# Rescheduling of the mean-square reduction and the scalar, vector and tensor queues in the plain opening tiles of the gate/up phase

A Trainium2 kernel in raw Bass, reviewed for correctness before it was run.

## The reference

~~~python
import jax, jax.numpy as jnp
from jax import lax
import numpy as np
D_MODEL = 1024
BATCH = 1
SEQ = 512
DEPTH = 2
DEC_BATCH = 1
DEC_SEQ = 64
PAST_LEN = 256
CHUNK = 64
EPS = 1e-6
ROPE_THETA = 10000.0
D_FF = 2816
NEG = -1e30
MLP_CHUNK = 128
A_GROUPS = 4
A_GDIM = 64
A_WIDTH = A_GROUPS * A_GDIM
B_HEADS = 8
B_KV_HEADS = 2
B_HEAD_DIM = 64
B_GROUP = B_HEADS // B_KV_HEADS
B_Q = B_HEADS * B_HEAD_DIM
B_KV = B_KV_HEADS * B_HEAD_DIM
WINDOW = 128
C_HEADS = 4
C_Q_LORA = 384
C_KV_LORA = 128
C_NOPE = 64
C_ROPE = 32
C_V = 64
MLA_Q_BLOCK = 128
SPLIT_SIZES = (A_WIDTH, A_WIDTH, B_Q, B_KV, B_KV, C_Q_LORA, C_KV_LORA, C_ROPE)
D_IN = sum(SPLIT_SIZES)
D_MIX = A_WIDTH + B_Q + C_HEADS * C_V
kernel_name = "hymba_chunk_stream_encoder_step"
def rmsnorm(x, g):
    xf = x.astype(jnp.float32)
    y = xf * lax.rsqrt(jnp.mean(xf * xf, axis=-1, keepdims=True) + EPS)
    return (y * g.astype(jnp.float32)).astype(x.dtype)
def rope(x, pos):
    d = x.shape[-1]
    half = d // 2
    inv = ROPE_THETA ** (-2.0 * jnp.arange(half, dtype=jnp.float32) / d)
    ang = pos.astype(jnp.float32)[:, None] * inv[None, :]
    cos = jnp.cos(ang)[:, None, :]
    sin = jnp.sin(ang)[:, None, :]
    xf = x.astype(jnp.float32)
    x1, x2 = xf[..., :half], xf[..., half:]
    return jnp.concatenate([x1 * cos - x2 * sin, x2 * cos + x1 * sin], axis=-1).astype(x.dtype)
def ffn_half(x, g, wg, wu, wd):
    h = rmsnorm(x, g)
    return x + 0.5 * ((jax.nn.silu(h @ wg) * (h @ wu)) @ wd)
def split_proj(z):
    offs = [int(o) for o in np.cumsum(SPLIT_SIZES)[:-1]]
    return jnp.split(z, offs, axis=-1)
def chunk_mask(n):
    i = jnp.arange(n)
    return (i[None, :] // CHUNK) <= (i[:, None] // CHUNK)
def chunk_mlp_prompt(u, v, ws, bs):
    B, S, _ = v.shape
    n = S // MLP_CHUNK
    w = jnp.where(chunk_mask(MLP_CHUNK)[None], ws, 0.0).astype(v.dtype)
    vb = v.reshape(B, n, MLP_CHUNK, A_GROUPS, A_GDIM)
    mixed = jnp.einsum('gij,bnjgc->bnigc', w, vb) + bs.T[None, None, :, :, None]
    return u * mixed.reshape(B, S, A_WIDTH)
def chunk_mlp_sample(u, v, ws, bs):
    B, T, _ = v.shape
    w = jnp.where(chunk_mask(T)[None], ws[:, :T, :T], 0.0).astype(v.dtype)
    vb = v.reshape(B, T, A_GROUPS, A_GDIM)
    mixed = jnp.einsum('gij,bjgc->bigc', w, vb) + bs[:, :T].T[None, :, :, None]
    return u * mixed.reshape(B, T, A_WIDTH)
def attend_sinks(q, k, v, sink, valid):
    s = jnp.einsum('...qhgd,...khd->...hgqk', q, k).astype(jnp.float32) * (B_HEAD_DIM ** -0.5)
    if valid is not None:
        s = jnp.where(valid, s, NEG)
    sk = sink.astype(jnp.float32).reshape(B_KV_HEADS, B_GROUP)[:, :, None, None]
    m = jnp.maximum(jnp.max(s, axis=-1, keepdims=True), sk)
    p = jnp.exp(s - m)
    den = jnp.sum(p, axis=-1, keepdims=True) + jnp.exp(sk - m)
    return jnp.einsum('...hgqk,...khd->...qhgd', (p / den).astype(v.dtype), v)
def swa_prompt(q, k, v, sink):
    B, S = q.shape[:2]
    n = S // CHUNK
    wc = WINDOW // CHUNK
    qb = q.reshape(B, n, CHUNK, B_KV_HEADS, B_GROUP, B_HEAD_DIM)
    pad = ((0, 0), (wc * CHUNK, 0), (0, 0), (0, 0))
    kp = jnp.pad(k, pad).reshape(B, n + wc, CHUNK, B_KV_HEADS, B_HEAD_DIM)
    vp = jnp.pad(v, pad).reshape(B, n + wc, CHUNK, B_KV_HEADS, B_HEAD_DIM)
    kb = jnp.concatenate([kp[:, j:j + n] for j in range(wc + 1)], axis=2)
    vb = jnp.concatenate([vp[:, j:j + n] for j in range(wc + 1)], axis=2)
    kpos = (jnp.arange(n)[:, None] - wc) * CHUNK + jnp.arange((wc + 1) * CHUNK)[None, :]
    valid = (kpos >= 0)[None, :, None, None, None, :]
    o = attend_sinks(qb, kb, vb, sink, valid)
    return o.reshape(B, S, B_Q)
def swa_sample(q, k, v, ck, cv, sink):
    B, T = q.shape[:2]
    qb = q.reshape(B, T, B_KV_HEADS, B_GROUP, B_HEAD_DIM)
    kk = jnp.concatenate([ck, k], axis=1)
    vv = jnp.concatenate([cv, v], axis=1)
    return attend_sinks(qb, kk, vv, sink, None).reshape(B, T, B_Q)
def mla_attend(q_lat, q_pe, ckv, kpe, mask):
    s = (jnp.einsum('...qhr,...kr->...hqk', q_lat, ckv)
         + jnp.einsum('...qhp,...kp->...hqk', q_pe, kpe)).astype(jnp.float32) * ((C_NOPE + C_ROPE) ** -0.5)
    if mask is not None:
        s = jnp.where(mask, s, NEG)
    p = jax.nn.softmax(s, axis=-1).astype(ckv.dtype)
    return jnp.einsum('...hqk,...kr->...qhr', p, ckv)
def mla_prompt(q_lat, q_pe, ckv, kpe):
    B, S, H, R = q_lat.shape
    nb = S // MLA_Q_BLOCK
    kchunk = jnp.arange(S) // CHUNK
    def blk(args):
        i, ql, qp = args
        qchunk = (i * MLA_Q_BLOCK + jnp.arange(MLA_Q_BLOCK)) // CHUNK
        mask = (kchunk[None, :] <= qchunk[:, None])[None, None]
        return mla_attend(ql, qp, ckv, kpe, mask)
    def to_blocks(t):
        return jnp.swapaxes(t.reshape((B, nb, MLA_Q_BLOCK) + t.shape[2:]), 0, 1)
    o = lax.map(blk, (jnp.arange(nb), to_blocks(q_lat), to_blocks(q_pe)))
    return jnp.swapaxes(o, 0, 1).reshape(B, S, H, R)
def token_mix(z, pos, ws, bs, sink, g_q, w_uq, w_uk, w_uv, g_kv, cache):
    B, T = z.shape[:2]
    u, va, q, k, vb, cq, ckv_raw, kpe_raw = split_proj(z)
    q = rope(q.reshape(B, T, B_HEADS, B_HEAD_DIM), pos)
    k = rope(k.reshape(B, T, B_KV_HEADS, B_HEAD_DIM), pos)
    vb = vb.reshape(B, T, B_KV_HEADS, B_HEAD_DIM)
    qc = (rmsnorm(cq, g_q) @ w_uq).reshape(B, T, C_HEADS, C_NOPE + C_ROPE)
    q_nope, q_pe = qc[..., :C_NOPE], rope(qc[..., C_NOPE:], pos)
    q_lat = jnp.einsum('bthn,hrn->bthr', q_nope, w_uk)
    ckv = rmsnorm(ckv_raw, g_kv)
    kpe = rope(kpe_raw[:, :, None, :], pos)[:, :, 0, :]
    if cache is None:
        a = chunk_mlp_prompt(u, va, ws, bs)
        b = swa_prompt(q, k, vb, sink)
        c_lat = mla_prompt(q_lat, q_pe, ckv, kpe)
        w = min(WINDOW, T)
        state = (k[:, T - w:], vb[:, T - w:], ckv, kpe)
    else:
        ck, cv, cckv, ckpe = cache
        a = chunk_mlp_sample(u, va, ws, bs)
        b = swa_sample(q, k, vb, ck, cv, sink)
        c_lat = mla_attend(q_lat, q_pe, jnp.concatenate([cckv, ckv], axis=1),
                           jnp.concatenate([ckpe, kpe], axis=1), None)
        state = (k, vb, ckv, kpe, va)
    c = jnp.einsum('bthr,hrv->bthv', c_lat, w_uv).reshape(B, T, C_HEADS * C_V)
    return jnp.concatenate([a, b, c], axis=-1), state
def layer(h, pos, cache, n1, w1g, w1u, w1d, nm, w_in, ws, bs, sink, g_q, w_uq, w_uk, w_uv, g_kv,
          w_out, n2, w2g, w2u, w2d):
    h = ffn_half(h, n1, w1g, w1u, w1d)
    z = rmsnorm(h, nm) @ w_in
    m, st = token_mix(z, pos, ws, bs, sink, g_q, w_uq, w_uk, w_uv, g_kv, cache)
    h = h + m @ w_out
    h = ffn_half(h, n2, w2g, w2u, w2d)
    return h, st
def setup_inputs(seed: int = 0) -> dict:
    key = jax.random.key(seed)
    ks = iter(jax.random.split(key, 32))
    def nrm(shape, scale):
        return jax.random.normal(next(ks), shape, jnp.float32) * scale
    def gain(shape):
        return 1.0 + nrm(shape, 0.02)
    swa_c = min(WINDOW, PAST_LEN)
    return {
        "x_prompt": nrm((BATCH, SEQ, D_MODEL), 1.0),
        "x_sample": nrm((DEC_BATCH, DEC_SEQ, D_MODEL), 1.0),
        "cache_swa_k": nrm((DEPTH, DEC_BATCH, swa_c, B_KV_HEADS, B_HEAD_DIM), 1.0),
        "cache_swa_v": nrm((DEPTH, DEC_BATCH, swa_c, B_KV_HEADS, B_HEAD_DIM), 1.0),
        "cache_mla_ckv": nrm((DEPTH, DEC_BATCH, PAST_LEN, C_KV_LORA), 1.0),
        "cache_mla_kpe": nrm((DEPTH, DEC_BATCH, PAST_LEN, C_ROPE), 1.0),
        "norm_ffn1": gain((DEPTH, D_MODEL)),
        "w1_gate": nrm((DEPTH, D_MODEL, D_FF), D_MODEL ** -0.5),
        "w1_up": nrm((DEPTH, D_MODEL, D_FF), D_MODEL ** -0.5),
        "w1_down": nrm((DEPTH, D_FF, D_MODEL), D_FF ** -0.5),
        "norm_mix": gain((DEPTH, D_MODEL)),
        "w_in": nrm((DEPTH, D_MODEL, D_IN), D_MODEL ** -0.5),
        "cm_w_s": nrm((DEPTH, A_GROUPS, MLP_CHUNK, MLP_CHUNK), MLP_CHUNK ** -0.5),
        "cm_b": 1.0 + nrm((DEPTH, A_GROUPS, MLP_CHUNK), 0.1),
        "swa_sink": nrm((DEPTH, B_HEADS), 0.5),
        "mla_norm_q": gain((DEPTH, C_Q_LORA)),
        "mla_w_uq": nrm((DEPTH, C_Q_LORA, C_HEADS * (C_NOPE + C_ROPE)), C_Q_LORA ** -0.5),
        "mla_w_uk": nrm((DEPTH, C_HEADS, C_KV_LORA, C_NOPE), C_KV_LORA ** -0.5),
        "mla_w_uv": nrm((DEPTH, C_HEADS, C_KV_LORA, C_V), C_KV_LORA ** -0.5),
        "mla_norm_kv": gain((DEPTH, C_KV_LORA)),
        "w_out": nrm((DEPTH, D_MIX, D_MODEL), D_MIX ** -0.5),
        "norm_ffn2": gain((DEPTH, D_MODEL)),
        "w2_gate": nrm((DEPTH, D_MODEL, D_FF), D_MODEL ** -0.5),
        "w2_up": nrm((DEPTH, D_MODEL, D_FF), D_MODEL ** -0.5),
        "w2_down": nrm((DEPTH, D_FF, D_MODEL), D_FF ** -0.5),
        "norm_final": gain((D_MODEL,)),
    }
def reference(x_prompt, x_sample, cache_swa_k, cache_swa_v, cache_mla_ckv, cache_mla_kpe,
              norm_ffn1, w1_gate, w1_up, w1_down, norm_mix, w_in, cm_w_s, cm_b, swa_sink,
              mla_norm_q, mla_w_uq, mla_w_uk, mla_w_uv, mla_norm_kv, w_out,
              norm_ffn2, w2_gate, w2_up, w2_down, norm_final):
    S = x_prompt.shape[1]
    T = x_sample.shape[1]
    past = cache_mla_ckv.shape[2]
    pos_p = jnp.arange(S, dtype=jnp.int32)
    pos_s = past + jnp.arange(T, dtype=jnp.int32)
    hp, hs = x_prompt, x_sample
    st_p, st_s = [], []
    for l in range(DEPTH):
        wts = (norm_ffn1[l], w1_gate[l], w1_up[l], w1_down[l], norm_mix[l], w_in[l],
               cm_w_s[l], cm_b[l], swa_sink[l], mla_norm_q[l], mla_w_uq[l], mla_w_uk[l],
               mla_w_uv[l], mla_norm_kv[l], w_out[l], norm_ffn2[l], w2_gate[l], w2_up[l], w2_down[l])
        hp, sp = layer(hp, pos_p, None, *wts)
        hs, ss = layer(hs, pos_s, (cache_swa_k[l], cache_swa_v[l], cache_mla_ckv[l], cache_mla_kpe[l]), *wts)
        st_p.append(sp)
        st_s.append(ss)
    y_prompt = rmsnorm(hp, norm_final)
    y_sample = rmsnorm(hs, norm_final)
    swa_k_prompt = jnp.stack([s[0] for s in st_p])
    swa_v_prompt = jnp.stack([s[1] for s in st_p])
    mla_ckv_prompt = jnp.stack([s[2] for s in st_p])
    mla_kpe_prompt = jnp.stack([s[3] for s in st_p])
    swa_k_sample = jnp.stack([s[0] for s in st_s])
    swa_v_sample = jnp.stack([s[1] for s in st_s])
    mla_ckv_sample = jnp.stack([s[2] for s in st_s])
    mla_kpe_sample = jnp.stack([s[3] for s in st_s])
    chunkmlp_v_sample = jnp.stack([s[4] for s in st_s])
    return (y_prompt, y_sample, swa_k_prompt, swa_v_prompt, mla_ckv_prompt, mla_kpe_prompt,
            swa_k_sample, swa_v_sample, mla_ckv_sample, mla_kpe_sample, chunkmlp_v_sample)
_drawn_inputs = setup_inputs
def setup_inputs(seed=0):
    import zlib
    import numpy as np
    out = dict(_drawn_inputs(seed))
    spreads = {}
    factors = {'norm_ffn1': 4.591,
     'swa_sink': 64.0,
     'mla_norm_q': 8.0,
     'mla_norm_kv': 2.875,
     'norm_ffn2': 5.832,
     'norm_final': 7.832,
     'cache_swa_k': 4.142,
     'cache_swa_v': 3.46,
     'cache_mla_ckv': 6.667,
     'cache_mla_kpe': 8.0,
     'cm_b': 4.206}
    for name, (base, spread) in spreads.items():
        noise = np.random.default_rng([zlib.crc32(name.encode()), seed]).standard_normal(out[name].shape)
        drawn = base * np.exp(spread * noise) if base else spread * noise
        out[name] = __import__('jax').numpy.asarray(drawn.astype(out[name].dtype))
    for name, factor in factors.items():
        out[name] = (out[name] * factor).astype(out[name].dtype)
    return out
~~~

## The kernel before

This version passed the check below.

Parts that the change does not touch are left out, as marked.

~~~python
from contextlib import ExitStack
import concourse.bass as bass
import numpy as np
from concourse import mybir
F32 = mybir.dt.float32
F32R = mybir.dt.float32r
ACT = mybir.ActivationFunctionType
ALU = mybir.AluOpType
AX_X = mybir.AxisListType.X
P = 128
D_MODEL, D_FF, DEPTH = 1024, 2816, 2
SEQ, DEC = 512, 64
NT = SEQ + DEC
HALF = NT // 2
THIRD_T = NT // 3
KD = D_MODEL // P
KF = D_FF // P
CHUNK = 64
EPS = 1e-6
A_WIDTH, A_GROUPS, A_GDIM = 256, 4, 64
B_HEADS, B_KV_HEADS, B_DIM = 8, 2, 64
B_GROUP = B_HEADS // B_KV_HEADS
C_HEADS, C_Q, C_KV, C_NOPE, C_ROPE, C_V = 4, 384, 128, 64, 32, 64
KQ = C_Q // P
WINDOW, PAST = 128, 256
B_SCALE = float(B_DIM) ** -0.5
C_SCALE = float(C_NOPE + C_ROPE) ** -0.5
NEG = -1e30
COL_U, COL_VA, COL_Q, COL_K = 0, 256, 512, 1024
COL_V, COL_CQ, COL_CKV, COL_KPE = 1152, 1280, 1664, 1792
ROW_B, ROW_C = A_WIDTH, A_WIDTH + B_HEADS * B_DIM
TILES = [(t * P, min(P, NT - t * P)) for t in range(5)]
RAW, RING = 2, 4
SLOT = 8 * P
WIN = ["k", "v", "q0", "q1", "q2", "q3", "va0", "va1", "u0", "u1", "ckv", "cq0", "cq1", "cq2", "kpe", "qn"]
DOWN_SLOTS = 2 * KD
F1D = 0
ZIN = F1D + DOWN_SLOTS
AB = ZIN + len(WIN)
CC = AB + 6
F2D = CC + 2
SLOTS = F2D + DOWN_SLOTS
KEY_SLOT = ZIN + WIN.index("kpe")
assert all(x % RING == 0 for x in (F1D, ZIN, AB, F2D, SLOTS))
MP = KF // 2
SETS = 2 * MP
KP = KD // 2
PHASE = 7 * SETS
A11, A12, S1, S2, S3, S4, A22 = range(7)
B11, B21, B22, T1, T2, T3, T4 = range(7)
ALONE, FIRST, SECOND, THIRD = range(4)
DOWN_ORDER = [16, 17, 18, 19] + list(range(7)) + [20, 21, 15]
DOWN_K = 7
NP = len(DOWN_ORDER)
BLOCK_K = 7
EVEN_K, ODD_K = slice(BLOCK_K, BLOCK_K + KD, 2), slice(BLOCK_K + 1, BLOCK_K + KD, 2)
DOWN_PAIR = [0, 1, 3, 2, 2, 2, 2, 3]
H_PARTS = 8
def down_first(n):
    return (15, 15, 0, 0)[n] if n < 4 else (0, 15)[n % 2]
def down_tile_of(n):
    return n % 2 if n < 4 else n // 2
def down_unit(g, j):
    return ((0 if g % 2 else 4) + j) % 8
def down_set(ph, g):
    return 4 * ph + g
def seat(p):
    return p % 2 if p < 2 else 1 - p % 2
PRODUCTS = {A11: (B11, ALONE, None), A12: (B21, FIRST, 0), S1: (T1, SECOND, 0), S2: (T2, FIRST, 1),
            S3: (T3, SECOND, 1), S4: (B22, THIRD, 0), A22: (T4, THIRD, 1)}
C11, C12, C21, C22, U2, U4, U3, P1 = range(8)
FOLD_ORDER = [(0, 1), (2, 3), (4, 5), (6, 7), (0, 2), (4, 6), (0, 4)]
FOLDS = len(FOLD_ORDER)
def squared(layer, w):
    return w == 0 or layer + 1 == DEPTH
def plain_before(layer, w):
    return 2 * layer + w
def set_number(layer, w, i, b):
    return layer * (2 * SETS) + (w * SETS + b) + 2 * i
def slot_dmas(s):
    if AB + 2 <= s < CC:
        return 2
    if ZIN <= s < AB:
        return {"q": 2, "kpe": 1 + KQ, "qn": KQ}.get(WIN[s - ZIN][:1] if WIN[s - ZIN][0] == "q" and WIN[s - ZIN] != "qn" else WIN[s - ZIN], 1)
    return 1
def slot_size(s):
    if F1D <= s < ZIN or F2D <= s < SLOTS:
        return DOWN_K * P
    if ZIN <= s < AB:
        return {"kpe": KD * C_ROPE + KQ * P, "qn": 2 * KQ * P}.get(WIN[s - ZIN], SLOT)
    return SLOT
def raw_from(s):
    return P if F1D <= s < ZIN or F2D <= s < SLOTS else 0
RAW_PER_LAYER = [sum(slot_dmas(s) for s in range(SLOTS) if s % RAW == r) for r in range(RAW)]
def raw_goal(layer, s, ahead):
    n = sum(slot_dmas(x) for x in range(s % RAW, s % SLOTS + 1, RAW))
    return (layer + s // SLOTS) * (16 * RAW_PER_LAYER[s % RAW]) + 16 * n + ahead * (16 // RAW)
MSLOTS = WIN + ["A0", "A1", "B0", "B1", "B2", "B3", "C0", "C1"]
UNITS = 2 * len(TILES)
MLA_TILES = [1, 3, 4, 2, 0]
PLAN = """z:k@0 w:q0 d:q2 sumx@1 w:q1 d:q3 sw:k z:v@2 w:q2 d:va0 rot:k z:q0@1 tw@0 z:q1@2 w:q3 d:va1 sw:q1 rot:q1
# ... lines 102 to 111 left out
MIX = [t.partition("@")[0] for t in PLAN]
PAIRS = {t.partition("@")[0]: int(t.partition("@")[2]) for t in PLAN if "@" in t}
SWAPPED = ("k", "q0", "q1", "q2", "q3")
# ... lines 115 to 157 left out
SLOT_STEPS = {ZIN + n: [f"z:{z}"] for n, z in enumerate(WIN)}
# ... lines 159 to 162 left out
SLOT_STARTS = {min(steps, key=MIX.index): s for s, steps in SLOT_STEPS.items()}
SLOT_ENDS = {max(steps, key=MIX.index): s for s, steps in SLOT_STEPS.items()}
# ... lines 165 to 169 left out
PE_STEPS = [s for s in MIX if s not in SLOT_ENDS and s in PAIRS]
SCORES = [s for s in MIX if split(s)[0] in ("S", "MS")]
EXPS = [s for s in MIX if split(s)[0] in ("E", "ME")]
TURNS = [s for s in MIX if split(s)[0] in ("T", "MT")]
VALUES = [s.replace("T:", "O:") for s in TURNS]
# ... lines 175 to 185 left out
ACT_STEPS = [x for s in MIX for x in scalar_ops(s)]
DVE_STEPS = [x for s in MIX for x in vector_ops(s)]
# ... lines 188 to 206 left out
def last_in_pair(steps, p):
    same = [s for s in steps if s in PAIRS and psum_pair(s) == p]
    return same[-1] if same else None
def tensor_needs(step):
    kind, arg = split(step)
# ... lines 212 to 248 left out
AHEAD = [1, 2]
G_FFN1, G_MIX, G_FFN2, G_Q, G_KV = 0, 24, 40, 56, 62
N_GAINS = 64
def build(nc, a, outs):
    ctx = ExitStack()
    with ctx:
        def at(name, shape, dtype, offset):
            return nc.alloc_sbuf_tensor_at(name, shape, dtype, offset=offset)
        def sb(name, shape, dtype=F32):
            return ctx.enter_context(nc.sbuf_tensor(name, shape, dtype))
        U = NT * 4
        ACT_BYTES, X_BYTES, TEMP_BYTES = 2 * KF * U, 2 * KD * U, 2 * U
        RING_BYTES = RING * SLOT * 4
# ... lines 262 to 307 left out
        UNIT = 7 * HALF * 4
# ... lines 309 to 372 left out
        KEYS = PAST + NT
# ... lines 374 to 387 left out
        ps = [ctx.enter_context(nc.psum_tensor(f"pair{p}", [P, 2, 512], F32)) for p in range(4)]
# ... lines 389 to 394 left out
        def sem(name):
            return ctx.enter_context(nc.semaphore(name))
# ... lines 397 to 449 left out
        MIX_IN_FIRST = 16 * 17
        N_MIX_IN = MIX_IN_FIRST + 16 * 3
        N_STORES = 9
# ... lines 453 to 652 left out
        def _(pool):
# ... lines 654 to 672 left out
            def fold_squares(layer, w, pairs):
                made, folded = updates(layer, (-1, 1)[w]), FOLDS * (2 * layer + w)
                for into, other in pairs:
# ... lines 676 to 678 left out
                    else:
                        pool.wait_ge(sq_folded, folded + n)
                    nc.gpsimd.tensor_tensor(out=squares[into][:, :], in0=squares[into][:, :], in1=squares[other][:, :], op=ALU.add).then_inc(sq_folded, 1)
            def plain_lows(layer, w, b):
                q = set_number(layer, w, 0, b)
# ... lines 684 to 714 left out
        def _(act):
# ... lines 716 to 725 left out
            def gain_at(col):
                return gains[:, col:col + 1] if isinstance(col, int) else gains[:, bass.ds(col, 1)]
            def square(m, count):
                act.wait_ge(h_ready, count + (m + 1))
                nc.scalar.activation(squares[m][:, :], h[:, m, :], ACT.Square).then_inc(sq_made, 1)
            def square_in_turn(m, count, added):
                act.wait_ge(h_ready, count + (m + 1))
# ... lines 733 to 738 left out
            def even(ph, p, count, gain_col):
                act.wait_ge(h_ready, count + (2 * p + 1))
                nc.scalar.activation(tf[p // 2][:, seat(p), 1, B11, :], h[:, 2 * p, 0:HALF], ACT.Copy, scale=gain_at(gain_col + 2 * p)).then_inc(t_even, 1)
                act.wait_ge(t_even, ph * KP + (p + 1))
                nc.scalar.activation(tr[p // 2][:, seat(p), 0, B11, :], tf[p // 2][:, seat(p), 1, B11, :], ACT.Copy).then_inc(t_high[0], 1)
            def even_combined(ph, p):
                act.wait_ge(t_sum, ph * (4 * KP) + (4 * p + 1))
                nc.scalar.activation(tr[p // 2][:, seat(p), 0, T1, :], tf[p // 2][:, seat(p), 1, T1, :], ACT.Copy).then_inc(t_high[2], 1)
            def odd(ph, p, count, gain_col):
                act.wait_ge(h_ready, count + (2 * p + 2))
                nc.scalar.activation(tf[p // 2][:, seat(p), 1, B21:T1, :], two(h[:, 2 * p + 1, :]), ACT.Copy, scale=gain_at(gain_col + 2 * p + 1)).then_inc(t_odd, 1)
                act.wait_ge(t_odd, ph * KP + (p + 1))
                nc.scalar.activation(tr[p // 2][:, seat(p), 0, B21:T1, :], tf[p // 2][:, seat(p), 1, B21:T1, :], ACT.Copy).then_inc(t_high[1], 1)
            def combined(ph, p):
                act.wait_ge(t_sum, ph * (4 * KP) + (4 * p + 4))
                nc.scalar.activation(tr[p // 2][:, seat(p), 0, T2:, :], tf[p // 2][:, seat(p), 1, T2:, :], ACT.Copy).then_inc(t_high[3], 1)
            def chunk(q, b, j):
# ... lines 756 to 762 left out
            def root(count, sums):
                act.wait_ge(sum_done, 2 * count + 2)
                nc.scalar.activation(sq_tmp[0:96, 0:THIRD_T], sums, ACT.Sqrt, bias=eps[0:96, 0:1]).then_inc(root_done, 2)
            def keep_scale(ph, part, pair, half):
                act.wait_ge(scale_made, 2 * ph + part + 1)
# ... lines 768 to 937 left out
            def opening(ph, q, count, gain_col, ahead, free):
                for p in range(KP):
                    act.wait_ge(h_ready, count + (2 * p + 1))
                    for half, (dst, signal) in enumerate(((tr[p // 2][:, seat(p), 0, B11, :], t_high[0]), (b12[:, p, 0, :], b12_high))):
                        nc.scalar.activation(dst, h[:, 2 * p, half * HALF:(half + 1) * HALF], ACT.Copy, scale=gain_at(gain_col + 2 * p)).then_inc(signal, 1)
                    ahead(2 * p)
                    act.wait_ge(h_ready, count + (2 * p + 2))
                    nc.scalar.activation(tr[p // 2][:, seat(p), 0, B21:T1, :], two(h[:, 2 * p + 1, :]), ACT.Copy, scale=gain_at(gain_col + 2 * p + 1)).then_inc(t_high[1], 1)
                    ahead(2 * p + 1)
                    if p in (1, 2):
                        free(p - 1)
                        plain_chunks(q, 0, p - 1)
            def plain_tiles(layer, w, gain_col, count, free):
                ph, q = 2 * layer + w, set_number(layer, w, 0, 0)
                def full(p):
                    nc.scalar.activation(x_even[:, p, :], h[:, 2 * p, 0:HALF], ACT.Copy, scale=gain_at(gain_col + 2 * p)).then_inc(t_even, 1)
                    nc.scalar.activation(x_odd[:, p], two(h[:, 2 * p + 1, :]), ACT.Copy, scale=gain_at(gain_col + 2 * p + 1)).then_inc(t_odd, 1)
                def keep_up(n):
                    act.wait_ge(chunk_used, 7 * q + (3, 7)[n])
                    nc.scalar.activation(acc[0][:, 2 * n:2 * n + 2, :], halves(n), ACT.Copy).then_inc(left_made, 1)
                def combined_of(p):
                    even_combined(ph, p)
                    combined(ph, p)
                full(0)
                square(0, count)
                square(1, count)
                full(1)
                square(2, count)
                square(3, count)
                free(2)
                plain_chunks(q + 1, 1, 0)
                square(4, count)
                square(5, count)
                combined_of(0)
                square(6, count)
                square(7, count)
                combined_of(1)
                keep_up(0)
                free(3)
                plain_chunks(q + 1, 1, 1)
                full(2)
                full(3)
                keep_up(1)
                combined_of(2)
                root(ph, ps[3][0:96, 0, 0:THIRD_T])
                combined_of(3)
                chunk(q + 2, 0, A11)
                chunk(q + 2, 0, A12)
                keep_scale(ph, 0, FIRST, 0)
                keep_scale(ph, 1, FIRST, 1)
                for j in (S1, S2):
                    chunk(q + 2, 0, j)
                for j in (S3, S4):
                    chunk(q + 2, 0, j)
                act.wait_ge(chunk_used, 7 * q + 14)
                chunk(q + 2, 0, A22)
            def mixing(layer):
                def did(name):
                    pe_did(act, layer, name)
                def emit(ins, name):
                    assert ACT_STEPS[emitted[0]] == name, (ACT_STEPS[emitted[0]], name)
                    emitted[0] += 1
                    ins.then_inc(act_step, 1)
                emitted = [0]
                def copy(out, src, name, **kw):
                    emit(nc.scalar.activation(out, src, ACT.Copy, **kw), name)
                def tok_copies(step, dst, src_w):
                    p = psum_pair(step)
                    copy(dst[:, 0:4, :], ps[p][:, 0, 0:4 * src_w].rearrange("p (t c) -> p t c", t=4), f"{step}.0")
                    copy(dst[0:DEC, 4, :], ps[p][0:DEC, 1, 0:src_w], f"{step}.1")
                for step in MIX:
                    kind, arg = split(step)
                    p = PAIRS.get(step)
# ... lines 1011 to 1013 left out
                    if kind == "sw":
# ... lines 1015 to 1020 left out
                        continue
                    if not scalar_ops(step):
                        continue
                    if kind == "z":
# ... lines 1025 to 1038 left out
                    if kind == "E":
                        i, jj, t0, nq, keys = swa_unit(arg)
                        W = sum(n for _, n in keys)
# ... lines 1042 to 1049 left out
                    if kind == "ME":
                        i, pair, t0, nq, keys = mla_unit(arg)
                        W = sum(n for _, n in keys)
# ... lines 1053 to 1135 left out
            act.wait_ge(const_made, 3)
            opening(0, 0, 0, 0, ahead_of_first, lambda r: None)
            for layer in range(DEPTH):
                gate_up(layer, 0, F1D, (lambda r: slot_done(act, layer - 1, F2D + 12 + r)) if layer else (lambda r: None))
                down_to_mixing(layer)
                mixing(layer)
                act.wait_ge(mix_stored, (layer + 1) * (16 * N_STORES))
                opening(2 * layer + 1, set_number(layer, 1, 0, 0), updates(layer, 1), layer * KD + G_FFN2,
                        lambda m: None, lambda r: slot_done(act, layer, CC - 2 + r))
                gate_up(layer, 1, F2D, lambda r: slot_done(act, layer, CC - 2 + r))
                down_to_gate_up(layer)
            act.wait_ge(sum_done, 4 * DEPTH + 1)
            nc.scalar.activation(root_tok[:, 0:4], ps[3][:, 0, 0:4], ACT.Sqrt, bias=eps[:, 0:1]).then_inc(root_done, 1)
            nc.scalar.activation(root_tok[0:DEC, 4:5], ps[3][0:DEC, 0, 4:5], ACT.Sqrt, bias=eps[0:DEC, 0:1]).then_inc(root_done, 1)
            act.wait_ge(y_scale, 1)
            for t, (t0, n) in enumerate(TILES):
# ... lines 1152 to 1154 left out
        def _(pe):
            pe.sem_inc(slot_used, RING)
            def product(p, tiles3, first=True, last=True, before=None):
                n = len(tiles3)
                for k, (w_h, w_l, x_h, x_l) in enumerate(tiles3):
                    if before is not None:
                        before(k)
                    for q, (w, x) in enumerate(((w_h, x_h), (w_h, x_l), (w_l, x_h))):
# ... lines 1163 to 1177 left out
            def gate_up(layer, w, x_count):
                ph = 2 * layer + w
                def one_set(i, b):
# ... lines 1181 to 1184 left out
                    for j in range(7):
# ... lines 1186 to 1190 left out
                        if opens and (b == 0 and j in (A11, A12, S1, S4)):
                            pe.wait_ge(h_ready, x_count + {A11: 5, A12: 6, S1: 7, S4: 8}[j])
                        if j == A11 and not opens:
                            pe.wait_ge(left_made, q - 1)
                        if j == A12 and after_plain:
# ... lines 1196 to 1198 left out
                        if j == A11 and opens and b == 1:
                            pe.wait_ge(root_done, 2 * ph + 2)
                        if not first and j in (A12, S1, S4):
                            pe.wait_ge(out_made, 4 * q - 4 + {A12: 1, S1: 3, S4: 4}[j])
                        out = ps[pair][:, b if pair == ALONE else half, 0:HALF]
                        for p in range(KP):
                            if first or after_plain:
                                pe.wait_ge(t_ready[B21 if t == B22 else t], ph * KP + (p + 1))
                            for n, (c, x) in enumerate(((ch, 0), (ch, 1), (cl, 0))):
                                mm = nc.tensor.matmul(out, c[:, j, p, :], tr[p // 2][:, seat(p), x, t, :], start=p == 0 and n == 0,
                                                      stop=p == KP - 1 and n == 2)
                        mm.then_inc(chunk_used, 1)
                        if first and j == S4:
                            mean_square()
                        if opens and b == 1 and j in (S4, A22):
                            spread_scale(int(j == A22))
                def sum_thirds(pair, half, parts):
                    for m, src in enumerate(parts):
                        for g in range(3):
# ... lines 1218 to 1220 left out
                def mean_square():
                    pe.wait_ge(sq_added, 2 * KD * layer + 1)
                    sum_thirds(ALONE, 1, [sq_sum])
                def spread_thirds(part, pair, half):
                    pe.wait_ge(rms_ready, 3 * layer + 2 * w + 1)
                    for g in ((0, 1), (2,))[part]:
                        col = (g % 2) * THIRD_T
                        mm = nc.tensor.matmul(ps[pair][:, half, col:col + THIRD_T], ident[0:96, 32 * g:32 * g + 1].broadcast_to([96, P]),
                                              sq_tmp[0:96, 0:THIRD_T], start=True, stop=True)
                    mm.then_inc(scale_made, 1)
                def spread_scale(part):
                    if part:
                        pe.wait_ge(rms_spread, 2 * ph + 1)
                    spread_thirds(part, ALONE, 0)
                def plain_tile(b, n, midway=None):
                    q = set_number(layer, w, 0, b)
                    pe.wait_ge(h_ready, x_count + (5 + 2 * b + n))
                    if b == 0 and n == 0:
                        pe.wait_ge(plain_low, 3 * plain_before(layer, w) + 1)
                    elif b == 1:
                        pe.wait_ge(plain_low, 3 * plain_before(layer, w) + n + 2)
                    else:
                        pe.wait_ge(low_by_pool, 2 * q + (n + 1))
                    arrival = b == 0 and n == 0
                    order = [(e, p) for p in range(KP) for e in range(2)] if arrival else [(e, p) for e in range(2) for p in range(KP)]
                    for at_k, (e, p) in enumerate(order):
                            j = 4 * b + 2 * n + e
                            if midway is not None and at_k == KP:
                                midway()
                            if arrival:
                                for signal, count in ((t_ready[B21], ph * KP),) if e else ((t_ready[B11], ph * KP), (b12_ready, plain_before(layer, w) * KP)):
                                    pe.wait_ge(signal, count + (p + 1))
                            for k, (c, x) in enumerate(((ch, 0), (ch, 1), (cl, 0))):
                                for half in range(2):
                                    src = tr[p // 2][:, seat(p), x, B21 + half, :] if e else b12[:, p, x, :] if half else tr[p // 2][:, seat(p), x, B11, :]
                                    mm = nc.tensor.matmul(ps[2 * b + n][:, half, 0:HALF], c[:, j, p, :], src,
                                                          start=at_k == 0 and k == 0, stop=at_k == KD - 1 and k == 2)
                    mm.then_inc(chunk_used, (3, 4)[n])
                def sum_squares():
                    pe.wait_ge(sq_folded, FOLDS * (ph + 1))
                    sum_thirds(3, 0, squares[:1])
                def spread():
                    pe.wait_ge(left_made, set_number(layer, w, 0, 0) + 2)
                    for part in range(2):
                        spread_thirds(part, FIRST, part)
                plain_tile(0, 0)
                plain_tile(0, 1)
                plain_tile(1, 0, sum_squares)
                pe.wait_ge(root_done, 2 * ph + 2)
                plain_tile(1, 1, spread)
                one_set(1, 0)
                one_set(1, 1)
                with pe.Fori(2, MP) as i:
                    for b in range(2):
                        one_set(i, b)
            def release(mm):
                mm.then_inc(slot_used, 1)
            def down(layer, w, base_slot, phase):
                ph = 2 * layer + w
                q = set_number(layer, w, MP - 1, 1)
                def down_tile(s, i, k):
                    return (*tile_w(s, i), fh[:, k, :], fl[:, k, :])
                def block_part(t, p, x):
                    src = (fh, fl)[x]
                    return {B11: src[:, BLOCK_K + 2 * p, 0:HALF], B21: src[:, BLOCK_K + 2 * p + 1, 0:HALF],
                            B22: src[:, BLOCK_K + 2 * p + 1, HALF:], T4: src[:, BLOCK_K + 2 * p, HALF:]}.get(t, td[:, p, x, min(max(t - T1, 0), 2), :])
                def plain(m):
                    for n in range(2):
                        s = base_slot + 2 * m + n
                        low_in(layer, s)
                        k0 = down_first(2 * m + n)
                        release(product(DOWN_PAIR[m], [down_tile(s, i, k0 + i) for i in range(DOWN_K)], first=n == 0, last=n == 1))
                def block_set(g):
                    n = down_set(ph, g)
                    for j in range(7):
# ... lines 1296 to 1312 left out
                        out = ps[pair][:, 0 if pair == ALONE else half, 0:HALF]
                        for p in range(KP):
                            for k, (c, x) in enumerate(((ch, 0), (ch, 1), (cl, 0))):
                                mm = nc.tensor.matmul(out, c[:, down_unit(g, j), p, :], block_part(t, p, x), start=p == 0 and k == 0,
                                                      stop=p == KP - 1 and k == 2)
                        mm.then_inc(d_used, 1)
                pe.wait_ge(left_made, q + 1)
# ... lines 1320 to 1338 left out
            def mixing(layer):
                s = ZIN
                for step in MIX:
                    kind, arg = split(step)
                    if step not in PAIRS:
                        continue
                    p = psum_pair(step)
# ... lines 1346 to 1354 left out
                    s = {"z": lambda: ZIN + WIN.index(arg), "qp": lambda: ZIN + WIN.index("kpe"), "qn": lambda: ZIN + WIN.index("qn"),
                         "A": lambda: AB + arg // 4, "B": lambda: AB + 2 + arg // 2}.get(kind, lambda: None)()
                    if kind == "z":
                        if step == "z:kpe":
# ... lines 1359 to 1365 left out
                        else:
                            before = None
                            if step == "z:k":
                                before = lambda k: pe.wait_ge(x_ready, layer * KD + (k + 1)) if k >= 6 else None
                            mm = product(p, x_tiles(s), before=before)
                    elif kind == "sumx":
# ... lines 1372 to 1440 left out
                    elif kind == "MS":
                        i, pair, t0, nq, keys = mla_unit(arg)
                        W = sum(n for _, n in keys)
# ... lines 1444 to 1549 left out
            for t in (3, 4):
                if t == 3:
                    pe.wait_ge(root_done, 4 * DEPTH + 2)
                else:
                    pe.wait_ge(y_left, 1)
# ... lines 1555 to 1559 left out
        def _(dve):
# ... lines 1561 to 1678 left out
            def clear_sum(count):
                nc.vector.memset(sq_sum[:, :], 0.0).then_inc(cleared, 1)
                dve.wait_ge(cleared, count + 1)
                stand_alone(dve)
            def make_scale(ph):
                dve.wait_ge(root_done, 2 * ph + 2)
                nc.vector.reciprocal(sq_tmp[0:96, 0:THIRD_T], sq_tmp[0:96, 0:THIRD_T]).then_inc(rms_ready, 1)
            def block(b, k, m):
# ... lines 1687 to 1706 left out
            def gain_of(col):
                return gains[:, col:col + 1]
            def even_sum(ph, p, count, gain_col, x=None):
                dve.wait_ge(h_ready, count + (2 * p + 1))
                dve.wait_ge(t_even, ph * KP + (p + 1))
                nc.vector.scalar_tensor_tensor(out=tf[p // 2][:, seat(p), 1, T1, :], in0=h[:, 2 * p, HALF:], scalar=gain_of(gain_col + 2 * p), in1=tf[p // 2][:, seat(p), 1, B11, :] if x is None else x,
                                               op0=ALU.mult, op1=ALU.subtract).then_inc(t_sum, 1)
            def odd_sums(ph, p, gain_col, x=None):
                n = ph * (4 * KP) + 4 * p
                x21, x22 = (tf[p // 2][:, seat(p), 1, B21, :], tf[p // 2][:, seat(p), 1, B22, :]) if x is None else x
                dve.wait_ge(t_odd, ph * KP + (p + 1))
                dve.wait_ge(t_sum, n + 1)
                nc.vector.tensor_tensor(tf[p // 2][:, seat(p), 1, T2, :], x22, tf[p // 2][:, seat(p), 1, T1, :], ALU.subtract).then_inc(t_sum, 1)
# ... lines 1720 to 1723 left out
            def t_low(ph, p, t):
                part = slice(t, t + (2 if t == B21 else 1))
                if t in (B11, B21, T1):
                    dve.wait_ge(t_sum, ph * (4 * KP) + 4 * p + {B11: 1, B21: 4, T1: 2}[t])
                dve.wait_ge(t_high[{B11: 0, B21: 1, T1: 2}.get(t, 3)], ph * KP + (p + 1))
                nc.vector.tensor_tensor(tr[p // 2][:, seat(p), 1, part, :], tf[p // 2][:, seat(p), 1, part, :], tr[p // 2][:, seat(p), 0, part, :].bitcast(F32), ALU.subtract).then_inc(t_ready[t], 1)
            def t_low_of_two(ph, p, t):
                dve.wait_ge(t_high[2 if t == T1 else 3], ph * KP + (p + 2))
                nc.vector.tensor_tensor(tr[p // 2][:, :, 1, t, :], tf[p // 2][:, :, 1, t, :], tr[p // 2][:, :, 0, t, :].bitcast(F32),
                                        ALU.subtract).then_inc(t_ready[t], 2)
            def gate_up(layer, w, base_slot):
# ... lines 1735 to 1757 left out
                def during(i, b):
# ... lines 1759 to 1761 left out
                    last = isinstance(i, int) and i == MP - 1 and b == 1
                    finish = b == 0 and not opens
                    def done(j):
                        dve.wait_ge(chunk_used, 7 * q + (j + 1))
                    after_plain = isinstance(i, int) and i == 1 and b == 0
                    if not first and not after_plain:
                        dve.wait_ge(chunk_used, 7 * q)
                        third_sums(q - 1, 1 - b)
                    if finish and not after_plain:
                        scale_gate(q - 1, 0)
                        scale_gate(q - 1, 1)
# ... lines 1773 to 1782 left out
                    if b == 1 and opens:
                        make_scale(ph)
                    done(S2)
                    if not opens:
                        dve.wait_ge(prod_ready, 2 * i + (ph * KF - (1 if finish else 0)))
                        dve.wait_ge(out_made, 4 * q - 4)
                    first_sums(q, b)
                    if not last:
                        combine(q + 1, 1 - b, S2)
                        chunk_low(q + 1, 1 - b, S1)
# ... lines 1793 to 1803 left out
                        third_sums(q, 1)
                        scale_gate(q, 0)
                        hidden_low(ph, 0)
                        scale_gate(q, 1)
                        low_for_pool(layer, base_slot + 2)
                        hidden_low(ph, 1)
                        hidden_low(ph, 2)
                        tile_out(i, 0)
                        tile_out(i, 1)
                        return
                    combine(q + 1, 1 - b, S3)
                    done(S4)
                    combine(q + 1, 1 - b, S4)
                    chunk_low(q + 1, 1 - b, S2)
                    chunk_low(q + 1, 1 - b, S3)
                    chunk_low(q + 1, 1 - b, S4)
                    chunk_low(q + 1, 1 - b, A22)
                def plain_tiles():
                    q, gain_col, count = set_number(layer, w, 0, 0), layer * KD + (G_FFN1, G_FFN2)[w], updates(layer, (-1, 1)[w])
                    dve.sem_inc(low_by_dve, 10)
                    dve.sem_inc(chunk_sum, 8)
                    dve.sem_inc(out_made, 8)
                    for g in (0, 2):
                        for p in (g, g + 1):
                            even_sum(ph, p, count, gain_col, x_even[:, p, :])
                            odd_sums(ph, p, gain_col, (x_odd[:, p, 0, :], x_odd[:, p, 1, :]))
                            if g == 0:
                                plain_chunk_low(q + 1, 1, p)
                        if g == 2:
                            make_scale(ph)
                        for t in (T1, T2, T3, T4):
                            t_low_of_two(ph, g, t)
                    dve.wait_ge(chunk_used, 7 * q + 3)
                    dve.wait_ge(chunk_used, 7 * q + 7)
                    combine(q + 2, 0, S1)
                    combine(q + 2, 0, S2)
                    chunk_low(q + 2, 0, S1)
                    for n in range(2):
                        dve.wait_ge(chunk_used, 7 * q + (10, 14)[n])
                        if n == 0:
                            dve.wait_ge(rms_spread, 2 * ph + 2)
                        nc.vector.tensor_tensor(acc[1][:, 2 * n:2 * n + 2, :], halves(2 + n), two(rms[:, :]), ALU.mult).then_inc(g_scaled, 1)
                        if n == 0:
                            combine(q + 2, 0, S3)
                            combine(q + 2, 0, S4)
                            chunk_low(q + 2, 0, S2)
                            chunk_low(q + 2, 0, S3)
                            chunk_low(q + 2, 0, S4)
                        else:
                            chunk_low(q + 2, 0, A22)
                plain_tiles()
                during(1, 0)
                during(1, 1)
                with dve.Fori(2, MP - 1) as i:
# ... lines 1858 to 1948 left out
            def down_to_gate_up(layer):
                count, ph, gain_col = updates(layer, 2), 2 * layer + 2, layer * KD + (G_FFN1 + KD)
                q = set_number(layer + 1, 0, 0, 0)
                def tail(plain_out, square_of):
                    if layer + 1 == DEPTH:
                        for m in range(KD):
                            if m >= 6:
                                plain_out(m)
                            dve.wait_ge(h_ready, count + m + 1)
                            nc.vector.tensor_scalar(y_in[:, m, :], h[:, m, :], gain_of(gain_col + m), None, ALU.mult).then_inc(y_ready, 1)
                            if m >= 4:
                                square_of(m)
# ... lines 1961 to 1972 left out
            def opening(ph, q, b12_before, gain_col, arrive):
# ... lines 1974 to 1976 left out
                def lows(m):
                    p, g, n = m // 2, m // 4, seat(m // 2)
                    if m % 2:
                        dve.wait_ge(t_high[1], ph * KP + (p + 1))
                        low(tr[g][:, n, 1, B21:T1, :], two(h[:, m, :]), m, tr[g][:, n, 0, B21:T1, :], t_ready[B21])
                    else:
                        dve.wait_ge(t_high[0], ph * KP + (p + 1))
                        low(tr[g][:, n, 1, B11, :], h[:, m, 0:HALF], m, tr[g][:, n, 0, B11, :], t_ready[B11])
                        dve.wait_ge(b12_high, b12_before * KP + (p + 1))
                        low(b12[:, p, 1, :], h[:, m, HALF:], m, b12[:, p, 0, :], b12_ready)
                for m in range(KD):
# ... lines 1988 to 1995 left out
            def mixing(layer):
# ... lines 1997 to 2011 left out
                for step in MIX:
# ... lines 2013 to 2105 left out
                    elif kind in ("S", "MS"):
# ... lines 2107 to 2109 left out
                        W = sum(n for _, n in keys)
# ... lines 2111 to 2129 left out
                    elif kind in ("E", "ME"):
# ... lines 2131 to 2133 left out
                        W = sum(n for _, n in keys)
# ... lines 2135 to 2182 left out
            for layer in range(DEPTH):
# ... lines 2184 to 2197 left out
                down_to_gate_up(layer)
            dve.wait_ge(root_done, 4 * DEPTH + 2)
            nc.vector.reciprocal(root_tok[:, :], root_tok[:, :]).then_inc(y_scale, 1)
            dve.wait_ge(y_scale, 1)
            for t, (t0, n) in enumerate(TILES):
                dve.wait_ge(y_done, t + 1)
                nc.vector.tensor_scalar(y_tok[0:n, t, 512:1024], ps[t % 4][0:n, 1, :], root_tok[0:n, t:t + 1], None, ALU.mult).then_inc(y_right, 1)
_INS = ["x_prompt", "x_sample", "cache_swa_k", "cache_swa_v", "cache_mla_ckv", "cache_mla_kpe",
        "norm_ffn1", "w1_gate", "w1_up", "w1_down", "norm_mix", "w_in", "cm_w_s", "cm_b", "swa_sink",
        "mla_norm_q", "mla_w_uq", "mla_w_uk", "mla_w_uv", "mla_norm_kv", "w_out",
        "norm_ffn2", "w2_gate", "w2_up", "w2_down", "norm_final"]
_OUTS = [(1, SEQ, D_MODEL), (1, DEC, D_MODEL),
# ... lines 2210 to 2213 left out
def matrices():
# ... lines 2215 to 2221 left out
    out[4, :C_ROPE] = np.tile(np.eye(C_ROPE), 4)
    return out
def rope_tables():
    pos = np.concatenate([np.arange(SEQ), PAST + np.arange(DEC)]).astype(np.float32)
    out = []
    for d in (B_DIM, C_ROPE):
# ... lines 2228 to 2230 left out
        for f in (np.cos, np.sin):
            out.append(np.tile(f(ang).astype(np.float32), (P // half, 1)))
    return np.stack(out)
def kernel(**inputs):
# ... lines 2235 to 2242 left out
    for name, value in given.items():
        v = _np.ascontiguousarray(value)
        arrays[f"in_{name}_dram"] = v
        args[name] = nc.dram_tensor(f"in_{name}_dram", v.shape, _mybir.dt.from_np(v.dtype), kind="ExternalInput").ap()
    outs = [nc.dram_tensor(f"out_{i}_dram", shape, _mybir.dt.float32, kind="ExternalOutput").ap()
# ... lines 2248 to 2252 left out
~~~

## The change

The change shortens the critical path that produces the RMS scale at the start of each feed-forward phase. The last pairwise fold on the Pool engine is dropped, and the tensor engine adds the two remaining partial sums by accumulating over `squares[0]` and `squares[4]`. The scalar engine makes the squares earlier and delays the last combined tiles until after the square root. The sum is now issued between the third and fourth plain tiles. The spread of the scale moves later into the fourth tile, so the tensor engine need not stand idle while the root is computed.

~~~diff
--- before.py
+++ after.py
@@ -68,9 +68,9 @@
     return p % 2 if p < 2 else 1 - p % 2
 PRODUCTS = {A11: (B11, ALONE, None), A12: (B21, FIRST, 0), S1: (T1, SECOND, 0), S2: (T2, FIRST, 1),
             S3: (T3, SECOND, 1), S4: (B22, THIRD, 0), A22: (T4, THIRD, 1)}
 C11, C12, C21, C22, U2, U4, U3, P1 = range(8)
-FOLD_ORDER = [(0, 1), (2, 3), (4, 5), (6, 7), (0, 2), (4, 6), (0, 4)]
+FOLD_ORDER = [(0, 1), (2, 3), (4, 5), (6, 7), (0, 2), (4, 6)]
 FOLDS = len(FOLD_ORDER)
 def squared(layer, w):
     return w == 0 or layer + 1 == DEPTH
 def plain_before(layer, w):
@@ -958,32 +958,30 @@
                 def combined_of(p):
                     even_combined(ph, p)
                     combined(ph, p)
                 full(0)
-                square(0, count)
-                square(1, count)
+                for m in range(4):
+                    square(m, count)
                 full(1)
-                square(2, count)
-                square(3, count)
+                square(4, count)
+                square(5, count)
                 free(2)
                 plain_chunks(q + 1, 1, 0)
-                square(4, count)
-                square(5, count)
-                combined_of(0)
                 square(6, count)
                 square(7, count)
+                combined_of(0)
                 combined_of(1)
-                keep_up(0)
                 free(3)
                 plain_chunks(q + 1, 1, 1)
+                keep_up(0)
                 full(2)
                 full(3)
                 keep_up(1)
-                combined_of(2)
                 root(ph, ps[3][0:96, 0, 0:THIRD_T])
-                combined_of(3)
                 chunk(q + 2, 0, A11)
                 chunk(q + 2, 0, A12)
+                combined_of(2)
+                combined_of(3)
                 keep_scale(ph, 0, FIRST, 0)
                 keep_scale(ph, 1, FIRST, 1)
                 for j in (S1, S2):
                     chunk(q + 2, 0, j)
@@ -1244,9 +1242,9 @@
                     arrival = b == 0 and n == 0
                     order = [(e, p) for p in range(KP) for e in range(2)] if arrival else [(e, p) for e in range(2) for p in range(KP)]
                     for at_k, (e, p) in enumerate(order):
                             j = 4 * b + 2 * n + e
-                            if midway is not None and at_k == KP:
+                            if midway is not None and at_k == KP + KP // 2:
                                 midway()
                             if arrival:
                                 for signal, count in ((t_ready[B21], ph * KP),) if e else ((t_ready[B11], ph * KP), (b12_ready, plain_before(layer, w) * KP)):
                                     pe.wait_ge(signal, count + (p + 1))
@@ -1257,17 +1255,17 @@
                                                           start=at_k == 0 and k == 0, stop=at_k == KD - 1 and k == 2)
                     mm.then_inc(chunk_used, (3, 4)[n])
                 def sum_squares():
                     pe.wait_ge(sq_folded, FOLDS * (ph + 1))
-                    sum_thirds(3, 0, squares[:1])
+                    sum_thirds(3, 0, [squares[0], squares[4]])
                 def spread():
                     pe.wait_ge(left_made, set_number(layer, w, 0, 0) + 2)
                     for part in range(2):
                         spread_thirds(part, FIRST, part)
                 plain_tile(0, 0)
                 plain_tile(0, 1)
-                plain_tile(1, 0, sum_squares)
-                pe.wait_ge(root_done, 2 * ph + 2)
+                plain_tile(1, 0)
+                sum_squares()
                 plain_tile(1, 1, spread)
                 one_set(1, 0)
                 one_set(1, 1)
                 with pe.Fori(2, MP) as i:
@@ -1824,14 +1822,14 @@
                     dve.sem_inc(chunk_sum, 8)
                     dve.sem_inc(out_made, 8)
                     for g in (0, 2):
                         for p in (g, g + 1):
+                            if p == 3:
+                                make_scale(ph)
                             even_sum(ph, p, count, gain_col, x_even[:, p, :])
                             odd_sums(ph, p, gain_col, (x_odd[:, p, 0, :], x_odd[:, p, 1, :]))
                             if g == 0:
                                 plain_chunk_low(q + 1, 1, p)
-                        if g == 2:
-                            make_scale(ph)
                         for t in (T1, T2, T3, T4):
                             t_low_of_two(ph, g, t)
                     dve.wait_ge(chunk_used, 7 * q + 3)
                     dve.wait_ge(chunk_used, 7 * q + 7)
~~~

## The check

The check is the build for the chip, then a run in the instruction-level simulator with its race detector on. The run must end, and the outputs must be finite and agree with the reference within bounds. The ways it can end:

A. it passes
B. a data race: two accesses to the same memory (SBUF, PSUM or DRAM) that nothing orders, a PSUM bank conflict among them
C. a semaphore race: a wait that different increments can meet, or an increment or clear that is not ordered with a wait and can change what the wait sees
D. deadlock or hang: instructions wait on each other for ever, whether the build finds the cycle, the simulator stops, or the run times out
E. NaN or inf turns up in an output or on the way
F. wrong values: finite, but they differ from the reference by more than the check allows
G. a read of memory that was never written or still holds another tile's data, or an access out of bounds
H. the build refuses the kernel: no space, an operand or instruction that the hardware rules do not allow, or a check of the builder such as low-precision accumulation
I. the chip stops the program with an error

## The review, before the run

**PSUM pair 3, half 0 (least trusted).** `sum_squares()` calls `sum_thirds(3, 0, [squares[0], squares[4]])`, so the sums land in `ps[3]`, half 0. The only reader is the scalar engine, in `root(ph, ps[3][0:96, 0, 0:THIRD_T])`, which covers columns 0 to 191. The next tensor work is `plain_tile(1, 1, spread)`. Its output is `ps[2 * b + n][:, half, 0:HALF]`, which is `ps[3]`, columns 0 to 287. Half 0 comes first, with `start=at_k == 0 and k == 0`. The first matmul of that tile therefore overwrites every value the root reads.

The old code held that matmul back with `pe.wait_ge(root_done, 2 * ph + 2)`. The diff removes that line. The remaining waits before the first matmul are these:
- `pe.wait_ge(h_ready, x_count + (5 + 2 * b + n))` asks for `x_count + 8`. That says all of `h` is updated and nothing about the root.
- `pe.wait_ge(plain_low, 3 * plain_before(layer, w) + n + 2)` asks for the third low part. The vector queue calls `plain_chunk_low(q + 1, 1, p)` at `p` = 0 and 1, before `make_scale(ph)`, which is the step that waits for the root. The matching scalar step, `plain_chunks(q + 1, 1, 1)`, also precedes `root`. Neither can carry an order from the root.

The tensor queue first learns of the root inside `spread`, through `pe.wait_ge(rms_ready, 3 * layer + 2 * w + 1)`. It is called at `at_k == KP + KP // 2`, which is 6. By then six of the eight k-steps, 6 × 3 × 2 = 36 matmuls, have been issued into pair 3. Half of them target half 0. The wait arrives too late to protect the read.

`sum_done` orders the sums before the root, but nothing orders the root before the next write. The Trainium skill's PSUM page also states that a TensorE write and a ScalarE read in one bank and quadrant must not coincide. The fault is present in the first phase, layer 0, `w` = 0. Depending on timing the root could also read gate products instead of mean squares, but the race detector should report the unordered pair first.

**Fold counts.** `FOLDS` becomes 6, and both `folded` and the wait `FOLDS * (ph + 1)` derive from it. After six folds `squares[0]` holds tiles 0 to 3 and `squares[4]` holds tiles 4 to 7, so the total is complete. Squares are still made in order 0 to 7, so `sq_made` thresholds keep their meaning.

**Two-part accumulation.** `sum_thirds` loops over parts outside and thirds inside, and the root reads 96 partitions. This fits one 32-partition quadrant per third, so one third's start need not clear another's partial sum. The matmul lines are not shown, but the multi-part form existed already.

**Deadlock.** `root` needs the sum, which needs `plain_tile(1, 0)`, which needs the low part made at `p` = 0. The vector engine now waits for the root before `even_sum` of `p` = 3. The scalar engine issues `root` before `combined_of(3)`, the step that needs that sum. `combined_of(0)` and `combined_of(1)` need `t_sum` up to 8, and `odd_sums` of `p` = 1 precedes the vector wait on `plain_chunks(q + 1, 1, 1)`. No cycle found.

**Pair 1 and the scale.** `spread` writes `FIRST` after `left_made` reaches `q + 2`, so both `keep_up` reads are finished. `sq_tmp` passes from root to reciprocal to spread through `root_done` and `rms_ready`. Safe.

**Chunk buffers.** `chunk(q + 2, 0, A11)` and `A12` still follow `root`, whose sum now comes after all of `plain_tile(1, 0)`. `A22` keeps its wait for `7 * q + 14`. Safe.

**Numerics.** The final addition moves from Pool to PSUM accumulation. That alone should stay within bounds.

Chances: A 2%, B 92%, C 1%, D 1%, E 1%, F 2%, G 0.5%, H 0.3%, I 0.2%.

Forecast: B

## The result

The version failed with a data race.

~~~text
PsumBankConflict: PSUM bank conflict (core 0): Activation READ(pair3) and the earlier PE WRITE(pair3) both use PSUM bank 6, partitions 0-31, and nothing orders them: the earlier instruction is PE instruction #207 and engine Activation is only synchronized with PE instructions through #194. Two engines may not access one 2048-byte PSUM bank within the same 32-partition quadrant at the same time, reads included and whether or not their bytes overlap (here partitions 0-127 on PE and 0-95 on Activation): the bank is one single-ported RAM per partition and the hardware does not arbitrate. On trn2 the NEFF runs to completion and NRT reports TRAINIUM_NC_ERROR_TYPE_PSUM_COLLISION (NRT_EXEC_COMPLETED_WITH_ERR, code 1004), a colliding read can return corrupted data and a colliding Activation or DVE write is mostly dropped; measured for every pairing of a PE write, an Activation read or write and a DVE read or write in one block, clean across quadrants and across banks. Order the two with a semaphore wait, or put them on different banks. (neuron-cc's scheduler fences such pairs, in a pass concourse does not run; Tile serializes the accesses to each PSUM bank.)
Prior Instruction I-4250 :  PE Matmult out=[dt.float32@pair3_set:[[1024, 128], [1, 288]]] in=[dt.float32r@t_parts1_65_set+4032:[[8064, 128], [1, 288]], dt.float32r@chunk_high_75_set+3328:[[4096, 128], [1, 128]]] start_tensor_calc=False stop_tensor_calc=False tile_size=(128, 128) tile_position=(0, 0) 
Current Instruction I-1318 : ACT Activation out=[dt.float32@sq_tmp_set:[[576, 96], [1, 192]]] in=[dt.float32@pair3_set:[[1024, 96], [1, 192]], dt.float32@eps_set:[[3, 96], [1, 1]], 1, 0] func=ActivationFunctionType.Sqrt  update:S[root_done]+=2
~~~

## The repair

A later version passed the same check. Against the failing version:

~~~diff
--- before.py
+++ after.py
@@ -970,19 +970,19 @@
                 square(7, count)
                 combined_of(0)
                 combined_of(1)
                 free(3)
                 plain_chunks(q + 1, 1, 1)
                 keep_up(0)
                 full(2)
                 full(3)
                 keep_up(1)
-                root(ph, ps[3][0:96, 0, 0:THIRD_T])
+                root(ph, ps[ALONE][0:96, 1, 0:THIRD_T])
                 chunk(q + 2, 0, A11)
                 chunk(q + 2, 0, A12)
                 combined_of(2)
                 combined_of(3)
                 keep_scale(ph, 0, FIRST, 0)
                 keep_scale(ph, 1, FIRST, 1)
                 for j in (S1, S2):
                     chunk(q + 2, 0, j)
                 for j in (S3, S4):
@@ -1250,19 +1250,20 @@
                                     pe.wait_ge(signal, count + (p + 1))
                             for k, (c, x) in enumerate(((ch, 0), (ch, 1), (cl, 0))):
                                 for half in range(2):
                                     src = tr[p // 2][:, seat(p), x, B21 + half, :] if e else b12[:, p, x, :] if half else tr[p // 2][:, seat(p), x, B11, :]
                                     mm = nc.tensor.matmul(ps[2 * b + n][:, half, 0:HALF], c[:, j, p, :], src,
                                                           start=at_k == 0 and k == 0, stop=at_k == KD - 1 and k == 2)
                     mm.then_inc(chunk_used, (3, 4)[n])
                 def sum_squares():
                     pe.wait_ge(sq_folded, FOLDS * (ph + 1))
-                    sum_thirds(3, 0, [squares[0], squares[4]])
+                    pe.wait_ge(left_made, set_number(layer, w, 0, 0) + 1)
+                    sum_thirds(ALONE, 1, [squares[0], squares[4]])
                 def spread():
                     pe.wait_ge(left_made, set_number(layer, w, 0, 0) + 2)
                     for part in range(2):
                         spread_thirds(part, FIRST, part)
                 plain_tile(0, 0)
                 plain_tile(0, 1)
                 plain_tile(1, 0)
                 sum_squares()
                 plain_tile(1, 1, spread)
~~~

## Which parts matter

Each of these was run through the same check:

- only the part of the repair at lines 1259 to 1259 (from `sum_thirds(3, 0, [squares[0], squares[4]])`) of the failing version: failed with a data race, as before

## Why

The failing version keeps the sum of squares in a PSUM area that the next plain tile overwrites, and removes the only wait that made the tensor engine hold back until that sum had been read.

`sum_squares()` writes with `sum_thirds(3, 0, [squares[0], squares[4]])`, so the sum lies in `ps[3]`, half 0. The scalar engine reads it in `root(ph, ps[3][0:96, 0, 0:THIRD_T])`. The next tensor work is `plain_tile(1, 1, spread)`, whose output `ps[2 * b + n][:, half, 0:HALF]` is also `ps[3]`. The version before had `pe.wait_ge(root_done, 2 * ph + 2)` directly before that tile. The change puts `sum_squares()` there and deletes the wait.

What is left before the tile's first matmul is a wait on `h_ready` and one on `plain_low`; the lines shown make neither follow the root. The first order from root to tensor engine is `rms_ready`, waited for in `spread_thirds`. `midway` runs it at `at_k == KP + KP // 2`, which is 6, after 6 × 3 × 2 = 36 matmuls into pair 3.

The message's operands place the write. The output is `pair3` with no offset, so half 0; with two banks to a pair that is bank 6.
- Weights: offset 3328 is 26 × 128, and 26 = 4 × 6 + 2, so `j` is 6 and `p` is 2. With `b` and `n` both 1, `e` is 0.
- Moving operand: `t_parts1` with offset 4032 is `tr[1]`, seat 1, `x` 0, `B11`, which again is `p` = 2.

That is the first matmul of the third k-step, with 2 × 6 = 12 matmuls of the tile before it, so it is the thirteenth. 207 − 13 = 194, the last tensor instruction the scalar engine was synchronized with. This fits #194 being the end of the sum, if the numbering does not count waits.

The checker calls the write the earlier access. By that order the start matmul had already overwritten columns 0 to 287 of half 0 before the root read columns 0 to 191. The root therefore came after the loss of its input.

The repair moves sum and read together to `ps[ALONE]`, half 1, a bank that `plain_tile(1, 1)` does not touch. Three points in the code support the new place:
- `plain_tile(0, 0)` left its result in pair 0, which `keep_up(0)` copies out. The added `pe.wait_ge(left_made, set_number(layer, w, 0, 0) + 1)` holds the sum until then.
- `one_set(1, 0)` uses half 0 of `ALONE`. Half 1 is next written by `one_set(1, 1)`, if `first`, whose line is left out, is false from set 1 on, so that `mean_square()` does not run.
- By then the tensor queue has passed the `rms_ready` wait, which follows `make_scale`, which waits for `root_done`.

So the repair cures the fault; it does not merely silence the check.

The run with only the part at line 1259 failed as before. The root then still read `ps[3]` while `plain_tile(1, 1)` wrote it, so the changed `root` line is needed. The `root` line alone was not run; by reading, it would take its input from where no sum was placed.

Restoring `pe.wait_ge(root_done, 2 * ph + 2)` before `plain_tile(1, 1, spread)` should also close the race, at the cost of the overlap (not run). The shorter `FOLD_ORDER`, the two-part sum, the new order of squares and the moved `make_scale` all stay in the passing version and are not the cause.

The message does not name the phase; the low number 207 fits the first.

## On a chip

Yes, where the two accesses coincide or the root comes late. The Trainium skill's PSUM page says that a TensorE write and a ScalarE read in one bank and quadrant at the same time raise a collision error (status 1004) and can return wrong data. By the code, the tile's `start` matmul also overwrites the sum, so a root that comes late takes the square root of partial gate products instead of the mean square; neither was run on a chip.

## The review in hindsight

The review named the fault and the letter. The step that decided it was to take the deleted `pe.wait_ge(root_done, 2 * ph + 2)` and ask which waits still stood before the first matmul of `plain_tile(1, 1, spread)`. It went through `h_ready` and `plain_low`, showed that neither follows the root, and found the first real order in `rms_ready` at `at_k` 6, after 36 matmuls.

It also put the sum, the root's read and the tile's output in the same half of `ps[3]`; for the read and the tile's write the message confirms this as bank 6. Its remark that "the root could also read gate products instead of mean squares" agrees with the order the checker printed, where the write came first. The parts it called safe, among them the fold counts, the two-part accumulation, the queue order, pair 1 and the chunk buffers, all stay in the version that passed, apart from the sum's new bank and the added `left_made` wait.

## What to carry to other kernels

When a wait is deleted or moved later to gain overlap, list every buffer whose reuse it protected, and find for each the next wait in that queue that carries the same order. A wait reached partway through a tile does not protect what the tile's first matmul overwrites. In PSUM, check by bank and quadrant: a small result parked in a bank that the next tile will fill needs its reader finished first, or another bank. Moving it to another bank needs at least two orders of its own: its write after the bank's last use, and its read before the bank's next use, reads by another engine included.
